# A change to a kernel

A Trainium2 kernel in raw Bass. Each change is traced through the code before it is run; then its result is given, and at the end why.

## The inputs

From the reference program:

~~~python
D_MODEL = 1024
BATCH = 1
SEQ = 512
DEPTH = 1
MLA_HEADS = 8
MLA_NOPE = 64
MLA_ROPE = 32
MLA_V = 64
MLA_Q_LORA = 512
MLA_KV_LORA = 256
DIL_HEADS = 8
DIL_HEAD_DIM = 64
DIL_PATTERNS = ((128, 1), (512, 4), (2048, 16))
DIL_WIDTH = DIL_HEADS * DIL_HEAD_DIM
MIX_WIDTH = MLA_HEADS * MLA_V + DIL_WIDTH
IN_COLS = MLA_Q_LORA + MLA_KV_LORA + MLA_ROPE + 3 * DIL_WIDTH
SPLITS = (MLA_Q_LORA,
          MLA_Q_LORA + MLA_KV_LORA,
          MLA_Q_LORA + MLA_KV_LORA + MLA_ROPE,
          MLA_Q_LORA + MLA_KV_LORA + MLA_ROPE + DIL_WIDTH,
          MLA_Q_LORA + MLA_KV_LORA + MLA_ROPE + 2 * DIL_WIDTH)
D_FF = 2816
CONV_WIDTH = 3
ROPE_THETA = 10000.0
EPS = 1e-6
Q_BLOCK = 128
NEG_INF = -1e30
DEPTH_2 = 2
MIX_WIDTH_2 = D_MODEL
DA_WIDTH = MIX_WIDTH_2 // 2
SC_WIDTH = MIX_WIDTH_2 // 4
LRU_WIDTH = MIX_WIDTH_2 - DA_WIDTH - SC_WIDTH
DA_HEAD_DIM = 64
DA_HEADS = DA_WIDTH // (2 * DA_HEAD_DIM)
NUM_BUCKETS = 32
MAX_DISTANCE = 128
SUBLN_EPS = 1e-5
SC_KERNEL = 3
def setup_inputs(seed=0):
    out = dict(first_inputs(seed))
    for name, value in second_inputs(seed + 1).items():
        if name != "x":
            out[name + "_2"] = value
    return out
def setup_inputs(seed=0):
    import zlib
    import numpy as np
    out = dict(_drawn_inputs(seed))
    spreads = {}
    factors = {'g_mix_norm': 5.883,
     'g_q_lat': 8.0,
     'g_kv_lat': 3.434,
     'g_mla_q_nope': 8.0,
     'g_mla_q_pe': 8.0,
     'g_mla_k_nope': 8.0,
     'g_mla_k_pe': 8.0,
     'g_dil_q': 8.0,
     'g_dil_k': 8.0,
     'b_conv': 4.054,
     'ffn1_norm_2': 4.244,
     'lam_k1_2': 5.199,
     'lam_k2_2': 8.0,
     'subln_gain_2': 20.081,
     'lru_conv_b_2': 113.392,
     'lru_ba_2': 200.0,
     'lru_bx_2': 200.0,
     'ffn2_norm_2': 6.284,
     'final_norm_2': 20.871,
     'lru_wa_2': 28.008,
     'lru_lambda_2': 25.312,
     'lru_conv_w_2': 8.0,
     'lru_wx_2': 8.0}
    for name, (base, spread) in spreads.items():
        noise = np.random.default_rng([zlib.crc32(name.encode()), seed]).standard_normal(out[name].shape)
        drawn = base * np.exp(spread * noise) if base else spread * noise
        out[name] = __import__('jax').numpy.asarray(drawn.astype(out[name].dtype))
    for name, factor in factors.items():
        out[name] = (out[name] * factor).astype(out[name].dtype)
    return out
~~~

## The kernel

This version passes the check below. Parts that the changes do not touch are left out, as marked.

~~~python
from contextlib import ExitStack
import math
import numpy as np
import concourse.bass as bass
from concourse import mybir
from concourse.alu_op_type import AluOpType as ALU
ACT = mybir.ActivationFunctionType
F32 = mybir.dt.float32
F32R = mybir.dt.float32r
I32 = mybir.dt.int32
P = 128
S = 512
# ... lines 13 to 70 left out
    at, n = {}, 0
# ... lines 72 to 74 left out
        at[name] = n
# ... lines 76 to 78 left out
    at, n = {}, 0
# ... lines 80 to 82 left out
        at[name] = n
        n += w
    return at, n
COL, NCOL = column_plan()
LCOL, NLCOL = layer_plan()
CONST = {name: n * P for n, name in enumerate(("ident", "ones", "perm64", "permq"))}
QAT = {3: (0, 0, 0), 2: (1, 0, 512), 0: (1, 384, 896), 1: (2, 0, 1024)}
KAT = {0: (0, 0, 0), 1: (1, 0, 512), 3: (1, 384, 896), 2: (2, 0, 1024)}
Q_ORDER = (3, 2, 0, 1)
# ... lines 92 to 94 left out
MAP_ROWS = {(0, 0): ((3, 1), slice(1, 4, 2)), (0, 1): ((3,), slice(3, 4)), (1, 0): ((2, 0), slice(0, 3, 2)), (1, 1): ((1, 2, 0), slice(0, 3))}
PACKED = 1280
# ... lines 97 to 107 left out
    def inc(self, kind, *step, by=1):
        if kind not in self.sems:
            self.sems[kind] = self.ctx.enter_context(self.nc.semaphore("s_" + kind))
        self.count[kind] = self.count.get(kind, 0) + by
        if self.built:
            assert self.value[step] == (kind, self.count[kind]), (kind, step)
        else:
            assert step not in self.value, step
            self.value[step] = (kind, self.count[kind])
        return self.sems[kind], by
    def land(self, kind, *step):
        return self.inc(kind, *step, by=16)
    def at(self, *step):
        if not self.built:
            return None, 0
        kind, v = self.value[step]
        return self.sems[kind], v
# ... lines 125 to 129 left out
def build(nc, wstream, ada_in, x_in, pos_in, cols_in, layer_in, const_in, strip_in, bucket_in, rel_in, lru_in, y_out):
    scratch = nc.dram_tensor("bias_by_distance", (8, 640), F32, kind="Internal").ap()
    strips_dram = nc.dram_tensor("bias_strips", (8, P, S), F32, kind="Internal").ap()
    with ExitStack() as ctx:
        sig = Signals(nc, ctx)
        inc, land, at = sig.inc, sig.land, sig.at
# ... lines 136 to 151 left out
        def region(name, tile, shape, dt=F32):
            return place(name, shape, dt, big + int(tile * TILE))
# ... lines 154 to 161 left out
        sel = place("sel", [P, 250])
# ... lines 163 to 168 left out
        stat = [place(f"stat{s}", [P, 16]) for s in range(4)]
        ps = ctx.enter_context(nc.psum_tensor("ps", [P, 8, S], F32))
        early = region("early", 0, [P, ADA_EARLY, UB, P])
        c32 = region("c32", 33.25, [P, DT, 32])
        part = [region(f"part{i}", 42 + 0.5 * i, [P, 2 * P]) for i in range(4)]
        lat_hi, lat_lo = region("lat_hi", 0, [P, 4, S], F32R), region("lat_lo", 4, [P, 4, S], F32R)
        zq, zk = region("zq", 0, [P, 4, S]), region("zk", 4, [P, 4, S])
        kpe = region("kpe", 8, [P, S])
        qn, qp, kn = region("qn", 17, [P, 4, S]), region("qp", 21, [P, 2, S]), region("kn", 4, [P, 4, S])
        qt, kt_ = region("qt", 9, [P, 8, S]), region("kt", 17, [P, 8, S])
        mla_out = [(region(f"mla_hi{i}", 9 + 2 * i, [P, S], F32R), region(f"mla_lo{i}", 10 + 2 * i, [P, S], F32R)) for i in range(4)]
        vt, zv = region("vt", 25, [P, 4, S]), region("zv", 17, [P, 4, S])
        sin_dil, cos_dq, cos_dk = (region(name, 29 + n, [P, S]) for n, name in enumerate(("sin_dil", "cos_dq", "cos_dk")))
        strip_row = region("strip_row", 32, [P, S])
        kv_hi, kv_lo = region("kv_hi", 33, [P, 2, S], F32R), region("kv_lo", 35, [P, 2, S], F32R)
        angles = [region("angle_dil", 34, [P, S]), region("angle_mla", 35, [P, S])]
        pos_i, rel = region("pos_i", 36, [1, S], I32), region("rel", 33, [32, 8])
        sin_mla, cos_q, cos_k = (region(name, 37 + n, [P, S]) for n, name in enumerate(("sin_mla", "cos_q", "cos_k")))
        onehot, dist = region("onehot", 38, [32, 2 * 640]), region("dist", 25, [8, 640])
        E = [region(f"E{s}", 33 + 2.5 * s, [P, PACKED]) for s in range(2)]
# ... lines 189 to 198 stand in the diff
            return up_hi if u == N_UP else whi[u % 2]
        def lo_of(u):
            return up_lo if u == N_UP else wlo[u % 2]
        def by_heads(w):
            return w[:].rearrange("p b n -> p (b n)").rearrange("p (k e n) -> p k e n", k=2, e=2)
        def of_heads(w):
            return w[:].rearrange("p b n -> p (b n)").rearrange("p (k h e d) -> p k h e d", k=2, h=8, e=2)
        SEL_Z, SEL_P, SEL_PE, SEL_LQ, SEL_LKV, ROW_R, ROW_ONE = 0, 34, 55, 72, 89, 217, 233
        TURN_GAIN = own[:, 4:6]
        KV_EPS, Q_EPS = own[0:10, 1:2], own[0:17, 2:3]
        def acc(a):
# ... lines 210 to 217 stand in the diff
            return w[:].rearrange("p (k h) n -> p k h n", k=4)[:, :, :, lo:lo + n]
        QUERY_PARTS = ((0, 256, 0, 64), (256, 384, 64, 32))
        z2 = region("z2", 0, [P, FT, S])
        EE = [[region(f"EE{h}{m}", 22 + 5 * h + 2.5 * m, [P, PACKED]) for m in range(2)] for h in range(2)]
        PT2 = region("PTT", 32, [P, PACKED])
        vtok2 = region("vtok2", 34.5, [P, 4, P])
        strip2 = [[region(f"strip{h}{m}", 35.5 + 2 * h + m, [P, S]) for m in range(2)] for h in range(2)]
        otok = tmp[0]
        W = [region(f"W{n}", 39.5 + n, [P, S]) for n in range(4)] + [tmp[3]]
        def C(name, w=P):
            return const[:, CONST[name]:CONST[name] + w]
# ... lines 229 to 232 left out
        def bank(b, m=P, n=S, lo=0):
            return ps[lo:lo + m, b, 0:n]
# ... lines 235 to 242 left out
        def ffn_gain(f, j):
            if f == "c":
                return col("ffn1_0", j)
            return lcol(int(f[1]), "mix" if f[0] == "1" else "next", j)
# ... lines 247 to 251 left out
        def tiny(h, n):
            at_ = 28 * (h % 2) + 4 * n
            return sel[:, at_:at_ + 4]
# ... lines 255 to 258 left out
        KEYS = [("kn", j) for j in range(4)]
# ... lines 260 to 263 left out
        SUMS_AFTER = {("qn", 1): 8, ("qn", 2): 9, ("kn", 2): 10}
# ... lines 265 to 270 left out
        def source(t):
# ... lines 272 to 276 left out
            if kind in ("qn", "kn"):
                return (qn if kind == "qn" else kn)[:, n, :], P, None, None, None
            return (zq if n < 4 else zk)[:, n % 4, :], P, None, cos_dq if n < 4 else cos_dk, sin_dil
        def pe_program(pe):
# ... lines 281 to 296 left out
            def total(b, key):
                pe.matmul(bank(b), C("ones"), rstd[:], start=True, stop=True).then_inc(*inc("total", "total", key))
            def total_last(key, last):
                pe.wait_ge(*at("added", key, DT - 2))
                pe.wait_ge(*at(last, 3))
                pe.matmul(bank(6), C("ones"), rstd[:], start=True, stop=False)
                pe.wait_ge(*at("x_sq", key, DT - 1))
                pe.matmul(bank(6), C("ones"), sq[1][:], start=False, stop=True).then_inc(*inc("total", "total", key))
            def ada_rows(a):
# ... lines 306 to 309 left out
                for kt in range(DT):
                    g = 32 * (kt % 4)
                    ins = pe.matmul(ps[g:g + 32, ROW_BANK[k % 2], 0:2 * P], c32[:, kt, :], early[:, a, 2 * kt:2 * kt + 2, :].rearrange("p b n -> p (b n)"),
# ... lines 313 to 339 left out
            pe.matmul(bank(1), C("ones")[0:1, :], tmp[1][0:1, :], start=True, stop=True).then_inc(*inc("pos", "pos"))
# ... lines 341 to 379 left out
            pe.matmul(ps[0:8, 1, 0:128], rel[:], onehot[:, 512:640], start=True, stop=True).then_inc(*inc("dist_mm", "dist_mm"))
# ... lines 381 to 388 left out
            pe.wait_ge(*at("sel"))
# ... lines 390 to 428 left out
            def statistics(t):
                n = NORMED.index(t)
                pe.wait_ge(*at("tile", t))
                if t == "pe":
                    ins = pe.matmul(bank(3), sel[0:96, SEL_PE:SEL_PE + P], sq[n % 2][0:96, :], start=False, stop=False)
                elif t[0] == "qn":
                    w = SEL_Z + 16 - 2 * t[1]
                    ins = pe.matmul(bank(3), sel[:, w:w + P], sq[n % 2][:], start=False, stop=False)
                elif t[0] == "qp":
                    w = SEL_P + 4 - 4 * t[1]
                    ins = pe.matmul(bank(3), sel[:, w:w + P], sq[n % 2][:], start=False, stop=(t[1] == 1))
                elif t[0] == "kn":
                    w = SEL_Z + 16 - 2 * t[1]
                    ins = pe.matmul(bank(2), sel[:, w:w + P], sq[n % 2][:], start=False, stop=(t[1] == 3))
                else:
                    w = SEL_Z + 16 - 2 * t[1]
                    pe.wait_ge(*at("sin", ("qp", 0)))
                    ins = pe.matmul(bank(7), sel[:, w:w + P], sq[n % 2][:], start=(t[1] == 0), stop=(t[1] == 7))
                ins.then_inc(*inc("stat", "stat", t))
            def turn(t):
# ... lines 449 to 454 left out
                elif t[0] == "qp":
# ... lines 456 to 458 left out
            def scale(t, b, *free):
                for step in free:
# ... lines 461 to 464 left out
                elif t == "pe":
                    pe.wait_ge(*at("r", "q"))
                    ins = pe.matmul(bank(b, 96), rows_4[:, 192:288], r_of["q"][:], start=True, stop=True)
                elif t[0] == "qn":
                    ins = pe.matmul(bank(b), rows[:, P * t[1]:P * t[1] + P], r_of["q"][:], start=True, stop=True)
                elif t[0] == "qp":
                    ins = pe.matmul(bank(b), rows_4[:, P * t[1]:P * t[1] + P], r_of["q"][:], start=True, stop=True)
                elif t[0] == "kn":
# ... lines 473 to 478 left out
            def head_scores(h, *free):
                for step in free:
                    pe.wait_ge(*at(*step))
                pe.wait_ge(*at("head", ("kn", h // 2)))
                pe.wait_ge(*at("k_pe"))
                if h > 0:
                    pe.wait_ge(*at("top", h - 1))
                for i in Q_ORDER:
                    b, off, _ = QAT[i]
                    ins = pe.matmul(ps[:, b, off:off + P * (i + 1)], qt[0:96, h, P * i:P * (i + 1)], kt_[0:96, h, 0:P * (i + 1)], start=True, stop=True)
                ins.then_inc(*inc("scores", "scores", h))
            def pair_scores(p, step):
                if step == 0:
                    pe.wait_ge(*at("head", ("z", p - 4)))
                    pe.wait_ge(*at("head", ("z", p)))
# ... lines 494 to 496 left out
                for e, i in MAP_STEP[step]:
                    b, off = MAP_AT[e, i]
                    lo, w = 64 * e, P * (i + 1)
                    ins = pe.matmul(ps[:, b, off:off + w], zq[lo:lo + 64, p - 4, P * i:w], zk[lo:lo + 64, p - 4, 0:w], start=True, stop=True)
                ins.then_inc(*inc("scores", "pair_scores", p, step))
            def head_values(h):
                pe.wait_ge(*(at("values_ok", h // 2) if h < 8 else at("tile", ("z", 8 + (h - 8) // 2))))
                if h:
                    pe.wait_ge(*at("turned", h - 1, 1))
                src = vt[:, h // 2, :] if h < 8 else zv[:, (h - 8) // 2, :]
                for j in range(4):
                    ins = pe.transpose(ps[:, 4, P * j:P * (j + 1)], src[:, P * j:P * (j + 1)], C("ident"))
# ... lines 509 to 515 stand in the diff
                    elif b == 1 and h % 2 == 0:
                        pe.wait_ge(*at("vtok", h))
                    else:
                        pe.wait_ge(*(at("turned", h - 1, 2 - b) if h else at("head", ("kn", 2))))
                    for j in range(4):
                        if KAT[j][0] == b:
                            for i in range(j, 4):
# ... lines 523 to 557 stand in the diff
                    pe.wait_ge(*at("lo", u))
                for step in free:
                    pe.wait_ge(*at(*step))
                for kt in range(4 * half, 4 * half + 4):
                    ins = mm3(bank(b), u % 2, kt * 2 + m, P, ahi[:, kt, :], alo[:, kt, :], kt == 0, kt == DT - 1)
                if half:
                    ins.then_inc(*(inc("unit", "unit", u) if m else inc("tile_mm", "z_mm", j)))
            product("pe")
# ... lines 566 to 568 left out
            for n, t in enumerate(PROJECTED):
# ... lines 570 to 582 left out
                if t == ("v", 2):
                    scale(("qn", 1), 0, ("head", "pe"))
                    scale(("qn", 2), 1, ("head", ("qn", 0)))
            z_half(0, 0, 6, ("sin", ("qp", 1)))
            scale(("qn", 3), 0, ("head", ("qn", 1)))
            scale(("qp", 0), 1, ("head", ("qn", 2)))
            z_half(0, 1, 6)
            scale(("qp", 1), 0, ("head", ("qn", 3)))
            statistics(("z", 0))
            scale("rms", 1, ("head", ("qp", 0)))
            scale(("kn", 0), 3)
            z_half(1, 0, 6, ("moved", ("z", 0)))
            scale(("kn", 1), 5, ("tile", ("v", 2)))
            z_half(1, 1, 6)
            scale(("kn", 2), 3, ("head", ("kn", 0)))
            scale(("kn", 3), 5, ("head", ("kn", 1)))
            head_scores(0, ("values_ok", 3), ("head", ("qp", 1)))
            statistics(("z", 1))
# ... lines 601 to 608 stand in the diff
                z_half(h + 2, 1, 6)
                if h:
                    head_turn(h, (2,))
                else:
                    head_turn(h, (0, 1))
                if h < 7:
                    head_scores(h + 1)
                if h == 0:
                    head_turn(h, (2,))
                if h < 6:
                    statistics(("z", h + 2))
                elif h == 6:
# ... lines 621 to 634 stand in the diff
            pair_scores(4, 1)
            z_half(11, 1, 6)
            scale(("z", 5), 7, ("head", ("z", 1)))
            def wo_part(c, kts):
                u = N_WO + c // 4
                if kts[0] == 0:
                    pe.wait_ge(*at("lo", u))
                    pe.wait_ge(*(at("x_part", c - 1) if c else at("tile", ("z", 11))))
                    pe.wait_ge(*at("out_lo", 3))
# ... lines 644 to 647 left out
            def wo_rest(c, kts, *free):
                u = N_WO + 2 + c // 4
                pe.wait_ge(*at("lo", u))
                for step in free:
# ... lines 652 to 656 left out
            for p in range(4, 8):
# ... lines 658 to 661 left out
                if p < 6:
                    scale(("z", p - 2), 7, ("head", ("z", p + 1)))
# ... lines 664 to 669 left out
                else:
                    wo_rest(0, (0, 1, 2), ("pair_top", 7, 1), ("out_lo", 6))
                wo_part(c + 1, (0, 1))
                head_turn(2 * p + 1, (0, 1))
                if p < 6:
                    scale(("z", p + 2), 7, ("head", ("z", p - 2)))
                wo_part(c + 1, (2, 3))
                head_turn(2 * p + 1, (2,))
                pair_mix(p)
# ... lines 679 to 685 left out
            for c in range(4):
                wo_rest(c, (3,), ("out_lo", 7))
            for c in range(4, 8):
                wo_rest(c, range(4), {4: ("turned", HEADS - 1, 2), 5: ("turned", HEADS - 1, 1), 6: ("out_lo", 7), 7: ("head", ("z", 7))}[c])
# ... lines 690 to 734 left out
            def layer(l):
# ... lines 736 to 760 left out
                def scores(h, step):
# ... lines 762 to 771 left out
                    ins.then_inc(*inc("scores", "scores2", l, h, step))
# ... lines 773 to 779 left out
                def turn(h, banks, *free):
                    for step in free:
                        pe.wait_ge(*at(*step))
                    for b in banks:
                        pe.wait_ge(*(at("turned2", l, h, 0) if b == 2 else at("prob2", l, h)))
                        for j in range(4):
                            if KAT[j][0] == b:
                                for i in range(j, 4):
                                    src, to = QAT[i][2] + P * j, KAT[j][1] + P * (i - j)
                                    ins = pe.transpose(ps[:, (3, 4, 3)[b], to:to + P], EE[h % 2][0][:, src:src + P], C("ident"))
                        ins.then_inc(*inc("turn", "turn2", l, h, b))
                def mix(h):
# ... lines 792 to 794 left out
                    for i in range(4):
                        if i < 3:
                            pe.wait_ge(*at("turned2", l, h, i))
                        for j in range(i + 1):
                            src = KAT[j][2] + P * (i - j)
                            ins = pe.matmul(ps[:, 5, P * i:P * (i + 1)], PT2[:, src:src + P], vtok2[:, j, :], start=(j == 0), stop=(j == i))
                    ins.then_inc(*inc("mix", "mix2", l, h))
                def features(h):
                    pe.wait_ge(*at("otok", l, h))
                    for i in range(4):
                        ins = pe.transpose(ps[:, 5, P * i:P * (i + 1)], otok[:, P * i:P * (i + 1)], C("ident"))
                    ins.then_inc(*inc("features", "features", l, h))
# ... lines 807 to 914 left out
        def act_program(act):
            def split(u):
                act.wait_ge(*at("raw", AT[UNITS[u]]))
                if u == N_UP:
                    act.wait_ge(*at("pair_mix", 7))
                elif u >= 2:
                    act.wait_ge(*at("unit", u - 2))
                act.activation(hi_of(u)[:], raw[AT[UNITS[u]] % 2][:], ACT.Copy).then_inc(*inc("hi", "hi", u))
# ... lines 923 to 929 left out
            def residual(name, gain, sum_key, banks_done, j0=0):
                for m in range(2 if gain else 0):
                    j = j0 + m
                    act.wait_ge(*at(name, j))
                    if gain:
                        if j == 0 and banks_done:
                            act.wait_ge(*at(*banks_done))
                        act.activation(ahi[:, j, :], x[:, j, :], ACT.Copy, scale=gain(j)).then_inc(*inc("a_hi", "a_hi", sum_key, j))
# ... lines 938 to 970 left out
            def ada_copy(a):
                k = EARLY.index(a)
                act.wait_ge(*at("ada_rows", a))
                act.activation(part[k % 4][:], ps[:, ROW_BANK[k % 2], 0:2 * P], ACT.Copy).then_inc(*inc("ada_copy", "ada_copy", a))
# ... lines 975 to 1026 left out
            def latent(kind, j, b, hi, gain, u=None):
                if u is not None:
                    act.wait_ge(*at("unit", u))
                act.activation(hi[:, j, :], bank(b), ACT.Copy, scale=col(gain, j)).then_inc(*inc("lat_hi", "lat_hi", kind, j))
# ... lines 1031 to 1045 left out
            def split_queries(g):
# ... lines 1047 to 1049 left out
                for n, (a, b, lo, w) in enumerate(QUERY_PARTS):
                    act.activation(by_tile(whi[u % 2])[:, :, a:b].rearrange("p k (h d) -> p k h d", h=4),
                                   of_queries(raw[AT["qb", g] % 2], lo, w), ACT.Copy).then_inc(*inc("hi", *(("hi", u) if n else ("hi_q", u))))
# ... lines 1053 to 1056 left out
            def squares(t, rows, b):
                n = NORMED.index(t)
                if n >= 2:
                    act.wait_ge(*at("stat", NORMED[n - 2]))
# ... lines 1061 to 1063 left out
            def projected(t):
                b = projected_bank(t)
                act.wait_ge(*(at("unit", UNIT_ENDS[t]) if t in UNIT_ENDS else at("tile_mm", t)))
                if t[0] == "v":
                    act.activation(vt[:, t[1], :], bank(b), ACT.Copy).then_inc(*inc("tile", "tile", t))
                else:
                    tile, rows, _, _, _ = source(t)
                    act.activation(tile, bank(b, rows), ACT.Copy)
                    squares(t, rows, b)
            def z_out(j, b):
                u = UNIT["z", 6 + j - j % 2]
                act.wait_ge(*(at("unit", u) if j % 2 else at("z_mm", j)))
                if j < 8:
                    act.activation((zq if j < 4 else zk)[:, j % 4, :], bank(b), ACT.Copy)
# ... lines 1078 to 1082 left out
                    for r in range(4):
                        w, to = slice(32 * r, 32 * r + 32), 32 * (r ^ 1)
                        ins = act.activation(tmp[n % 2][to:to + 32, :], ps[w, b, :], ACT.Copy, scale=TURN_GAIN[w, j // 4:j // 4 + 1])
                    ins.then_inc(*inc("moved", "moved", ("z", j)))
                else:
                    act.activation(zv[:, j - 8, :], bank(b), ACT.Copy).then_inc(*inc("tile", "tile", ("z", j)))
            def head_seed(kind, b, n, bias):
                out = seed_of[kind]
                act.wait_ge(*at("r_clear", kind))
                act.wait_ge(*at("stat", {"q": ("qp", 1), "kv": ("kn", 3), "z": ("z", 7)}[kind]))
                act.activation(out[0:n, :], ps[0:n, b, :], ACT.Ln, bias=bias).then_inc(*inc("head_seed", "head_log", kind))
                act.wait_ge(*at("head_log", kind))
                act.activation(out[0:n, :], out[0:n, :], ACT.Exp, scale=-0.5).then_inc(*inc("head_seed", "head_seed", kind))
            def split_kv():
                act.wait_ge(*at("raw", AT["kvb", 0]))
                act.wait_ge(*at("unit", N_KVB - 2))
                for kt in range(2):
                    for e in range(2):
                        act.activation(by_heads(whi[N_KVB % 2])[:, kt, e, :].rearrange("p (h d) -> p h d", h=8),
                                       of_heads(raw[AT["kvb", 0] % 2])[:, kt, :, e, :], ACT.Copy).then_inc(*inc("hi", *(("hi", N_KVB) if kt and e else ("hi_kv", kt, e))))
            for t in PROJECTED:
# ... lines 1104 to 1108 left out
                if t == ("kn", 0):
                    act.wait_ge(*at("own"))
                    head_seed("q", 3, 17, Q_EPS)
                if t == ("kn", 1):
# ... lines 1113 to 1116 left out
            z_out(1, 6)
            def head_exp(h):
                act.wait_ge(*at("top", h))
                st, e = stat[h % 2], E[h % 2]
                for i in Q_ORDER:
                    w = slice(QAT[i][2], QAT[i][2] + P * (i + 1))
                    ins = act.activation(e[:, w], e[:, w], ACT.Exp, bias=st[:, 4 + i:5 + i], accum_out=st[:, 8 + i:9 + i])
                ins.then_inc(*inc("exp", "exp", h))
# ... lines 1125 to 1143 stand in the diff
                    st, maps = stat_pair(p, e), E_pair[p][e]
                    for i in MAP_ROWS[step, e][0]:
                        w = slice(QAT[i][2], QAT[i][2] + P * (i + 1))
# ... lines 1147 to 1153 stand in the diff
            for h in range(8):
                if h % 2 == 0 and h:
                    pair_out(h // 2 - 1)
                if h % 2:
                    split(9 + h // 2)
                if h == 0:
                    z_out(h + 2, 6)
                head_turned(h)
# ... lines 1162 to 1166 left out
                elif h < 7:
# ... lines 1168 to 1201 left out
            def convolved(f, i, m, off):
# ... lines 1203 to 1208 left out
                elif off == 0:
# ... lines 1210 to 1212 left out
            def feed_forward(f, sum_key, gain, root_key=None):
                for i in range(HALF):
# ... lines 1215 to 1230 left out
                    for m in range(2):
                        act.wait_ge(*at("product" if f == "c" else "up_out", f, i, m))
                        act.activation(hhi[:, 2 * i + m, :], tmp[m][:], ACT.Copy).then_inc(*inc("h_hi", "h_hi", f, 2 * i + m))
# ... lines 1234 to 1240 left out
            def layer(l):
# ... lines 1242 to 1247 left out
                def exp(h, step):
                    act.wait_ge(*at("top2", l, h, step))
                    for m in range(2):
                        st, e = stat[2 * (h % 2) + m], EE[h % 2][m]
# ... lines 1252 to 1254 left out
                    ins.then_inc(*inc("exp", "exp2", l, h, step))
                def values(h):
# ... lines 1257 to 1259 left out
                    act.activation(vtok2[:], ps[:, 4, :].rearrange("p (j d) -> p j d", j=4), ACT.Copy).then_inc(*inc("vtok", "vtok2", l, h))
                def turned(h):
                    if h > 0:
                        act.wait_ge(*at("mix2", l, h - 1))
                    for b, w, to in ((0, 512, 0), (1, 512, 512), (2, 256, 1024)):
                        act.wait_ge(*at("turn2", l, h, b))
                        act.activation(PT2[:, to:to + w], ps[:, (3, 4, 3)[b], 0:w], ACT.Copy).then_inc(*inc("turned", "turned2", l, h, b))
# ... lines 1267 to 1278 left out
                def head_out(h):
                    act.wait_ge(*at("features", l, h))
                    act.activation(mixed_parts(h)[0], bank(5), ACT.Copy, scale=lsmall[l][:, 6:7]).then_inc(*inc("mixed_hi", "mixed_hi", l, h))
                def split_mixed(n):
                    act.wait_ge(*at("mixed", l, n))
                    act.activation(mixed_parts(n)[0], z2[:, MIXED_AT[n], :], ACT.Copy).then_inc(*inc("mixed_hi", "mixed_hi", l, n))
# ... lines 1285 to 1306 left out
                def conv_in(f):
                    act.wait_ge(*at("conv_p", l, f))
                    act.activation(z2[:, 16 + f, :], z2[:, 18 + f, :], ACT.Copy, scale=lcol(l, "sc_w", 4 + f)).then_inc(*inc("sc_1", "sc_1", l, f))
# ... lines 1310 to 1380 left out
        def dve_program(dve):
# ... lines 1382 to 1583 left out
            for l in range(LAYERS):
# ... lines 1585 to 1592 left out
                dve.reciprocal(a[:, 14:16], a[:, 14:16]).then_inc(*inc("decay", "decay_r", l))
# ... lines 1594 to 1621 left out
            def head_root(kind, b, n, bias):
                y, t, r = seed_of[kind][0:n, :], newton[0:n, :], r_of[kind]
                dve.wait_ge(*at("head_seed", kind))
                dve.wait_ge(*at("stat", {"q": ("qp", 1), "kv": ("kn", 3), "z": ("z", 7)}[kind]))
# ... lines 1626 to 1633 left out
            def head(t, b):
                dve.wait_ge(*at("scale", t))
                tile, rows, _, _, _ = source(t)
                if t[0] in ("qn", "kn"):
                    if t[0] == "kn":
                        dve.wait_ge(*at("head", ("qp", 1)))
                    out, n = (qt, 0) if t[0] == "qn" else (kt_, 2)
                    for e in range(2):
                        w = slice(64 * e, 64 * e + 64)
                        ins = dve.scalar_tensor_tensor(out[0:64, 2 * t[1] + e, :], tile[w], gains[w, n:n + 1], ps[w, b, :], ALU.mult, ALU.mult)
                elif t[0] == "qp":
                    dve.wait_ge(*at("roped", t))
                    for i in range(4):
                        w = slice(32 * i, 32 * i + 32)
                        ins = dve.tensor_tensor(qt[64:96, 4 * t[1] + i, :], tile[w], ps[w, b, :], ALU.mult)
# ... lines 1649 to 1651 left out
                ins.then_inc(*inc("head", "head", t))
# ... lines 1653 to 1670 left out
            head("pe", 0)
            head(("qn", 0), 1)
            head(("qn", 1), 0)
            head_root("kv", 2, 10, KV_EPS)
            head(("qn", 2), 1)
            head(("qn", 3), 0)
            head(("qp", 0), 1)
            head(("qp", 1), 0)
# ... lines 1679 to 1683 left out
            head(("kn", 0), 3)
            split(8)
            head(("kn", 1), 5)
            head(("kn", 2), 3)
            head(("kn", 3), 5)
            def head_top(h):
                dve.wait_ge(*at("scores", h))
# ... lines 1691 to 1694 left out
                st = stat[h % 2]
                for i in Q_ORDER:
                    b, off, to = QAT[i]
                    w = P * (i + 1)
                    dve.tensor_tensor_reduce(out=E[h % 2][:, to:to + w], in0=ps[:, b, off:off + w], in1=strip_row[:, S - w:S],
                                             scale=96.0 ** -0.5, scalar=-3e38, op0=ALU.add, op1=ALU.max,
                                             accum_out=st[:, i:i + 1]).then_inc(*inc("row_max", "row_max", h, i))
                dve.wait_ge(*at("row_max", h, Q_ORDER[-1]))
                dve.tensor_scalar(st[:, 4:8], st[:, 0:4], -1.0, None, ALU.mult).then_inc(*inc("top", "top", h))
            def pair_top(p, step):
# ... lines 1705 to 1707 left out
                elif step == 0:
                    dve.wait_ge(*at("turn", 2 * p - 3, 2))
                for e in range(2):
                    st, maps = stat_pair(p, e), E_pair[p][e]
                    for i in MAP_ROWS[step, e][0]:
                        b, off = MAP_AT[e, i]
                        w, to = P * (i + 1), QAT[i][2]
                        ins = dve.tensor_tensor_reduce(out=maps[:, to:to + w], in0=ps[:, b, off:off + w], in1=strip_row[:, S - w:S],
                                                       scale=64.0 ** -0.5, scalar=-3e38, op0=ALU.add, op1=ALU.max, accum_out=st[:, i:i + 1])
                    ins.then_inc(*inc("row_max", "row_max_p", p, step, e))
                for e in range(2):
                    st, at_ = stat_pair(p, e), MAP_ROWS[step, e][1]
                    dve.wait_ge(*at("row_max_p", p, step, e))
                    ins = dve.tensor_scalar(st[:, 4:8][:, at_], st[:, 0:4][:, at_], -1.0, None, ALU.mult)
                ins.then_inc(*inc("top", "pair_top", p, step))
            def pair_norm(p):
                for e in range(2):
                    st, maps = stat_pair(p, e), E_pair[p][e]
                    dve.wait_ge(*at("pair_exp", p, 1, e))
                    dve.reciprocal(st[:, 12:16], st[:, 8:12]).then_inc(*inc("row_r", "row_r", 2 * p + e))
                    dve.wait_ge(*at("row_r", 2 * p + e))
                    for i in Q_ORDER:
# ... lines 1730 to 1755 stand in the diff
                if h == 6:
                    head_root("z", 7, 16, EPS[0:16])
# ... lines 1758 to 1772 stand in the diff
            head(("z", 1), 7)
            split(13)
            pair_top(4, 1)
            head(("z", 5), 7)
            pair_norm(4)
            def x_wo(c):
                j, u = c % 8, N_WO + c // 4
# ... lines 1780 to 1786 left out
            for p in range(4, 8):
# ... lines 1788 to 1794 left out
                if p < 6:
                    head(("z", p - 2), 7)
# ... lines 1797 to 1801 left out
                if p < 6:
                    head(("z", p + 2), 7)
# ... lines 1804 to 1888 left out
            def layer(l):
# ... lines 1890 to 1898 left out
                def top(h, step):
# ... lines 1900 to 1903 left out
                    for m in range(2):
                        if step == 0:
                            dve.wait_ge(*at("strip2", l, h, m))
                        st, e = stat[2 * slot + m], EE[slot][m]
                        for i in MAP_ROWS[step, m][0]:
                            b, off = MAP_AT[m, i]
                            w, to = P * (i + 1), QAT[i][2]
# ... lines 1911 to 1913 left out
                    for m in range(2):
                        st, at_ = stat[2 * slot + m], MAP_ROWS[step, m][1]
# ... lines 1916 to 1918 left out
                def prob(h):
# ... lines 1920 to 1923 left out
                    dve.reciprocal(st1[:, 12:16], st1[:, 8:12]).then_inc(*inc("row_sum_r", "row_sum_r2", l, h))
# ... lines 1925 to 1938 left out
                def sub_scale(h):
# ... lines 1940 to 1948 left out
                    if h > 0:
                        dve.wait_ge(*at("features", l, h - 1))
                    dve.tensor_tensor(otok[:].rearrange("p (i d) -> p i d", i=4), ps[:, 5, :].rearrange("p (i d) -> p i d", i=4),
                                      tiny(h, SCALE).unsqueeze(2).broadcast_to([P, 4, P]), ALU.mult).then_inc(*inc("otok", "otok", l, h))
# ... lines 1953 to 2095 left out
        def pool_program(pool):
# ... lines 2097 to 2101 left out
            pool.memset(sel[:], 0.0).then_inc(*inc("constants", "sel_clear"))
# ... lines 2103 to 2107 left out
            pool.memset(sel[0:64, SEL_Z + 16:SEL_Z + 17], 1.0 / 64).then_inc(*inc("constants", "sel_low"))
            pool.wait_ge(*at("sel_low"))
            for i in range(4):
                pool.memset(sel[32 * i:32 * i + 32, SEL_P + 12 + i:SEL_P + 13 + i], 1.0 / 32).then_inc(*inc("constants", "sel_p", i))
                pool.wait_ge(*at("sel_p", i))
            pool.memset(sel[64:P, SEL_Z + 17:SEL_Z + 18], 1.0 / 64)
            pool.memset(sel[64:96, SEL_PE + 16:SEL_PE + 17], 1.0 / 32).then_inc(*inc("constants", "sel"))
            pool.wait_ge(*at("sel"))
            pool.wait_ge(*at("const"))
            pool.tensor_tensor(own[0:10, 3:4], C("ident")[0:10, 8:9], C("ident")[0:10, 9:10], ALU.add).then_inc(*inc("constants", "own_a"))
            pool.wait_ge(*at("own_a"))
            pool.tensor_tensor(sel[:, ROW_ONE:ROW_ONE + 17], C("ident")[:, 0:17], C("ident")[:, 32:49], ALU.add).then_inc(*inc("constants", "row_one"))
            pool.tensor_scalar(KV_EPS, own[0:10, 3:4], 1e-6 - 1e-12, 1e-12, ALU.mult, ALU.add)
            pool.tensor_scalar(Q_EPS, C("ident")[0:17, 16:17], 1e-6 - 1e-12, 1e-12, ALU.mult, ALU.add).then_inc(*inc("constants", "own"))
# ... lines 2122 to 2136 left out
            for r in range(4):
                w, at_ = slice(32 * r, 32 * r + 32), COL["g_dq"]
# ... lines 2139 to 2151 left out
            pool.wait_ge(*at("head", ("qp", 1)))
            pool.dma_start(kt_[64:96, :, :], kpe[64:96, :].unsqueeze(1).broadcast_to([32, 8, S])).then_inc(*land("d_kpe", "k_pe"))
            for j in range(8):
                if j == 5:
                    pool.wait_ge(*at("scores", 5))
# ... lines 2157 to 2228 left out
        for program, engine in programs:
# ... lines 2230 to 2293 left out
def constants():
    ident = np.eye(P)
# ... lines 2296 to 2378 left out
~~~

## The check

Each version is built for the chip and then run in the instruction-level simulator with its race detector on. The run must end, and the outputs must be finite and agree with the reference within bounds. A version can fail by a data race, a semaphore race, a deadlock, NaN or inf, wrong values, a read of memory that it has not written, or a refusal by the build. The simulator fills memory that was never written with NaN and refuses most reads of bytes that still belong to an earlier tile. The race detector takes semaphore waits and drains, with what follows from them, as order. Queue order serves between TensorE's matmuls and transposes, except in the row-tile case below; on another engine it does not order a compute instruction's write after an earlier compute instruction's read, whatever the distance. It also counts as data races, when nothing orders them, two engines on one PSUM bank and 32-partition quadrant, reads included; two matmuls from different row tiles of one tiling mode into one bank and quadrant; and two Pool instructions in which different Q7 cores both read or both write the same 16 partitions, the cores being counted from each operand's start partition. A wait on an engine's compute instruction covers its earlier compute instructions. Most reads of SBUF or PSUM bytes last written under another tensor's name are refused, padding included.

## Change 1, to the kernel above

~~~diff
--- before.py
+++ after.py
@@ -189,10 +189,15 @@
         PT, vtok = region("PT", 38, [P, PACKED]), region("vtok", 40.5, [P, 4, P])
         E_pair = {p: E if p % 2 else [region(f"EX{p}{e}", 24 + 2.5 * e, [P, PACKED]) for e in range(2)] for p in range(4, 8)}
         PT_pair = (PT, region("PT_odd", 29, [P, PACKED]))
+        PT_low, PT_high, PT_rest = region("PT_low", 17, [P, 1024]), region("PT_high", 22, [P, 1024]), region("PT_rest", 43.5, [P, 256])
+        def turned_map(h, at_, w):
+            if h % 2 and h < 8:
+                return PT_rest[:, at_ - 1024:at_ - 1024 + w] if at_ >= 1024 else (PT_high if h == 7 else PT_low)[:, at_:at_ + w]
+            return PT_pair[h % 2][:, at_:at_ + w]
         seed_of = {"q": region("seed_q", 40, [17, S]), "kv": rstd, "z": region("seed_z", 21, [16, S])}
         r_of = {"q": region("r_q", 40, [P, S], F32R), "kv": place("r_kv", [P, S], F32R, at_rstd), "z": region("r_z", 21, [P, S], F32R)}
         rows, rows_4 = region("rows", 41.5, [P, 16 * 64], F32R), region("rows_4", 24, [P, 9 * 32], F32R)
-        otok1, newton = region("otok1", 8, [P, S]), region("newton", 23, [17, S])
+        newton = region("newton", 23, [17, S])
         turn_by = {"q": region("turn_q", 41, [P, P]), "k": region("turn_k", 41.25, [P, P])}
         up_hi, up_lo = region("up_hi", 33, [P, UB, P], F32R), region("up_lo", 37, [P, UB, P], F32R)
         def hi_of(u):
@@ -210,8 +215,6 @@
             return (sq if a >= 20 else tmp[2:4])[BY_DVE.index(a) % 2]
         def stat_pair(p, e):
             return stat[2 * (1 - p % 2) + e]
-        def row_r(p):
-            return sel[:, ROW_R + 8 * (p % 2):ROW_R + 8 * (p % 2) + 8]
         def by_tile(w):
             return w[:, 0:12, :].rearrange("p (k t) n -> p k (t n)", k=4)
         def of_queries(w, lo, n):
@@ -509,7 +512,7 @@
                 ins.then_inc(*inc("values", "values", h))
             def head_turn(h, banks):
                 maps = E[h % 2] if h < 8 else E_pair[h // 2][h % 2]
-                pe.wait_ge(*(at("exp", h) if h < 8 else at("norm", h)))
+                pe.wait_ge(*at("norm", h))
                 for b in banks:
                     if b == 2:
                         pe.wait_ge(*at("turned", h, 0))
@@ -523,35 +526,15 @@
                                 src, to = QAT[i][2] + P * j, KAT[j][1] + P * (i - j)
                                 ins = pe.transpose(ps[:, (3, 4, 3)[b], to:to + P], maps[:, src:src + P], C("ident"))
                     ins.then_inc(*inc("turn", "turn", h, b))
-            def head_mix(h, *free):
-                e = h % 2
-                for step in free:
-                    pe.wait_ge(*at(*step))
-                pe.wait_ge(*at("vtok", h - e))
-                if e == 0 and h:
-                    pe.wait_ge(*at("out_lo", h // 2 - 1))
-                for i in range(4):
-                    if i < 3:
-                        pe.wait_ge(*at("turned", h, i))
-                    lo = P * i + 64 * e
-                    for j in range(i + 1):
-                        src = KAT[j][2] + P * (i - j)
-                        ins = pe.matmul(ps[:, 5, lo:lo + 64], PT[:, src:src + P], vtok[:, j, 64 * e:64 * e + 64], start=(j == 0), stop=(j == i))
-                ins.then_inc(*inc("mix", "mix", h))
             def pair_mix(p):
                 pe.wait_ge(*at("vtok", 2 * p))
-                pe.wait_ge(*at("out_lo", p - 1))
+                pe.wait_ge(*(at("out_lo", p - 1) if p else at("head", ("kn", 3))))
                 for j, b in ((0, 0), (1, 1), (3, 1), (2, 2)):
                     pe.wait_ge(*at("turned", 2 * p + 1, b))
                     src, w = KAT[j][2], S - P * j
                     for e in range(2):
-                        ins = pe.matmul(ps[64 * e:64 * e + 64, 5, P * j:S], vtok[:, j, 64 * e:64 * e + 64], PT_pair[e][:, src:src + w], start=(j == 0), stop=(j == 2))
+                        ins = pe.matmul(ps[64 * e:64 * e + 64, 5, P * j:S], vtok[:, j, 64 * e:64 * e + 64], turned_map(2 * p + e, src, w), start=(j == 0), stop=(j == 2))
                 ins.then_inc(*inc("mix", "pair_mix", p))
-            def pair_features(p):
-                pe.wait_ge(*at("otok", p))
-                for i in range(4):
-                    ins = pe.transpose(ps[:, 5, P * i:P * (i + 1)], otok1[:, P * i:P * (i + 1)], C("ident"))
-                ins.then_inc(*inc("features", "pair_features", p))
             def z_half(j, half, b, *free):
                 u, m = UNIT["z", 6 + j - j % 2 if j < 8 else 6 + j - j % 2], j % 2
                 if half == 0:
@@ -601,8 +584,6 @@
             head_values(0)
             for h in range(8):
                 z_half(h + 2, 0, 6, ("moved", ("z", h + 1)) if h < 7 else ("tile", ("z", 8)))
-                if h % 2 == 0 and h:
-                    pair_features(h // 2 - 1)
                 if h:
                     pe.wait_ge(*at("mod", 10 + h))
                     head_turn(h, (0, 1))
@@ -621,14 +602,16 @@
                     scale(("z", 0), 7)
                 else:
                     scale(("z", 4), 7, ("head", ("z", 0)))
-                head_mix(h, *([("head", ("kn", 3))] if h == 0 else []))
+                if h % 2:
+                    pair_mix(h // 2)
+                else:
+                    pe.wait_ge(*at("turned", h, 2))
                 ada_sums(11 + h, 3, 0)
                 if h % 2 and h < 7:
                     head_values(h + 1)
             z_half(10, 0, 6, ("tile", ("z", 9)))
             pair_scores(4, 0)
             z_half(10, 1, 6)
-            pair_features(3)
             scale(("z", 1), 7, ("head", ("z", 4)))
             head_values(8)
             z_half(11, 0, 6, ("tile", ("z", 10)))
@@ -1125,19 +1108,21 @@
             def head_values(h):
                 act.wait_ge(*at("values", h))
                 if h:
-                    act.wait_ge(*(at("mix", h - 1) if h <= 8 else at("pair_mix", h // 2 - 1)))
+                    act.wait_ge(*at("pair_mix", h // 2 - 1))
                 act.activation(vtok[:], ps[:, 4, :].rearrange("p (j d) -> p j d", j=4), ACT.Copy).then_inc(*inc("vtok", "vtok", h))
             def head_turned(h):
-                if h == 9:
+                if h >= 2 and h != 9:
+                    act.wait_ge(*at("pair_mix", h // 2 - 1))
+                if h == 1:
+                    act.wait_ge(*at("scores", 1))
+                elif h == 7:
+                    act.wait_ge(*at("scores", 6))
+                    act.wait_ge(*at("r", "z"))
+                elif h == 9:
                     act.wait_ge(*at("roped", ("z", 7)))
-                elif h >= 10:
-                    act.wait_ge(*at("pair_mix", h // 2 - 1))
-                elif h >= 1:
-                    act.wait_ge(*at("mix", h - 1))
-                out = PT if h < 8 else PT_pair[h % 2]
                 for b, w, to in ((0, 512, 0), (1, 512, 512), (2, 256, 1024)):
                     act.wait_ge(*at("turn", h, b))
-                    act.activation(out[:, to:to + w], ps[:, (3, 4, 3)[b], 0:w], ACT.Copy).then_inc(*inc("turned", "turned", h, b))
+                    act.activation(turned_map(h, to, w), ps[:, (3, 4, 3)[b], 0:w], ACT.Copy).then_inc(*inc("turned", "turned", h, b))
             def pair_exp(p, step):
                 act.wait_ge(*at("pair_top", p, step))
                 for e in range(2):
@@ -1147,7 +1132,7 @@
                         ins = act.activation(maps[:, w], maps[:, w], ACT.Exp, bias=st[:, 4 + i:5 + i], accum_out=st[:, 8 + i:9 + i])
                     ins.then_inc(*inc("exp", "pair_exp", p, step, e))
             def pair_out(p):
-                act.wait_ge(*(at("pair_features", p) if p < 4 else at("pair_mix", p)))
+                act.wait_ge(*at("pair_mix", p))
                 act.activation(mla_out[p][0][:] if p < 4 else ahi[:, p, :], bank(5), ACT.Copy).then_inc(*inc("out_hi", "out_hi", p))
             head_values(0)
             head_exp(0)
@@ -1730,26 +1715,26 @@
                         w = slice(QAT[i][2], QAT[i][2] + P * (i + 1))
                         ins = dve.tensor_scalar(maps[:, w], maps[:, w], st[:, 12 + i:13 + i], None, ALU.mult)
                     ins.then_inc(*inc("norm", "norm", 2 * p + e))
-            def head_sum(h):
+            def head_norm(h):
+                st, maps = stat[h % 2], E[h % 2]
                 dve.wait_ge(*at("exp", h))
-                if h >= 4:
-                    dve.wait_ge(*at("otok", h // 2 - 2))
-                dve.reciprocal(row_r(h // 2).rearrange("p (i e) -> p e i", e=2)[:, h % 2, :], stat[h % 2][:, 8:12]).then_inc(*inc("row_r", "row_r", h))
-            def pair_otok(p):
-                dve.wait_ge(*at("mix", 2 * p + 1))
-                dve.wait_ge(*at("row_r", 2 * p + 1))
-                dve.wait_ge(*(at("pair_features", p - 1) if p else at("k_pe")))
-                dve.tensor_tensor(otok1[:].rearrange("p (g d) -> p g d", d=64), ps[:, 5, :].rearrange("p (g d) -> p g d", d=64),
-                                  row_r(p).unsqueeze(2).broadcast_to([P, 8, 64]), ALU.mult).then_inc(*inc("otok", "otok", p))
+                dve.reciprocal(st[:, 12:16], st[:, 8:12]).then_inc(*inc("row_r", "row_r", h))
+                dve.wait_ge(*at("row_r", h))
+                for i in Q_ORDER:
+                    w = slice(QAT[i][2], QAT[i][2] + P * (i + 1))
+                    ins = dve.tensor_scalar(maps[:, w], maps[:, w], st[:, 12 + i:13 + i], None, ALU.mult)
+                ins.then_inc(*inc("norm", "norm", h))
             def pair_out(p):
                 hi, lo = mla_out[p] if p < 4 else (ahi[:, p, :], alo[:, p, :])
                 dve.wait_ge(*at("out_hi", p))
                 dve.tensor_tensor(lo[:] if p < 4 else lo, bank(5), (hi[:] if p < 4 else hi).bitcast(F32), ALU.subtract).then_inc(*inc("out_lo", "out_lo", p))
             head_top(0)
             sine(("z", 1))
+            head_norm(0)
             ada_acc(11)
             for h in range(8):
                 if h:
+                    head_norm(h)
                     ada_out(10 + h, 3, 0)
                 if h % 2 == 0 and h:
                     pair_out(h // 2 - 1)
@@ -1758,15 +1743,12 @@
                 ada_acc(12 + h)
                 if h % 2:
                     split(9 + h // 2)
-                head_sum(h)
                 if h < 7:
                     head_top(h + 1)
                 if h < 6:
                     sine(("z", h + 2))
                 else:
                     head(("z", 4 * (h - 6)), 7)
-                if h % 2:
-                    pair_otok(h // 2)
             ada_out(18, 3, 0)
             pair_top(4, 0)
             pair_out(3)
~~~

### Trace

1. Inventory.
 - Regions: PT_low (17, 1024 floats), PT_high (22, 1024), PT_rest (43.5, 256) and `turned_map` are added. otok1 (tile 8) and `row_r` (columns of sel) go.
 - PE: `head_turn` always waits norm. `head_mix` and `pair_features` go. `pair_mix(p)` serves p=0..3 in bank 5. Even heads get a bare wait on turned(h,2).
 - ACT: `head_values`, `head_turned` and `pair_out` get other waits, and the turned copies get other destinations.
 - DVE: `head_sum` and `pair_otok` go. `head_norm` writes stat columns 12:16 and E in place.

2. Sizes. Regions such as kt_ = [P,8,S] at 17 with vt at 25 show one tile as 512 floats. PT_low is 17..19, PT_high 22..24 and PT_rest 43.5..44. part3, [P,256] at 43.5, already ends at 44, so the area does not grow. rows ends at 43.5.

3. Do the indices in `turned_map` fit? ACT writes (0,512), (512,512) and (1024,256). For an odd h<8 the first two go to PT_low or PT_high at 0:1024, and the third to PT_rest 0:256. `pair_mix` reads with KAT: j=0 at 0 w=512, j=1 at 512 w=384, j=3 at 896 w=128, j=2 at 1024 w=256. No read straddles 1024; 896+128 ends exactly there.

4. Is PT_low free at head 1? Tiles 17 and 18 are kt_ heads 0 and 1. `act.wait_ge(*at("scores", 1))` comes after PE's last read of both. Scores themselves wait k_pe and head kn 0, and kn heads wait head qp 1, so the older qn reads and the Pool DMA are behind as well. Head 2 of kt_ is tile 19, outside. Closed.

5. PT_low at heads 3 and 5: the wait is pair_mix(0) and pair_mix(1), each the last reader of the previous odd map. Then zv begins at 17: `z_out(8)` writes tile 17 and `z_out(9)` tile 18. z8 waits z_mm 8, issued by PE in iteration 6 after pair_mix(2), which read head 5's map. PE matmuls complete in program order, as the Trainium skill states for TensorE, so the overwrite is ordered. Head 7 must avoid tile 17, and it does.

6. PT_high at head 7: tiles 22, 23 are kt_ heads 5, 6 and newton at 23. The waits are pair_mix(2), scores 6 and r z. `head_root("z")` runs at h == 6 on DVE and uses newton; its inner lines are left out, but r is its product. r_z at 21 and EX40 at 24 are untouched. PT_rest was last used by head 5 and pair_mix(2) covers that; for head 1 its earlier owner is part3, long consumed.

7. Even maps in PT: head 2 waits pair_mix(0), 4 pair_mix(1), 6 pair_mix(2), 8 pair_mix(3). Head 9 keeps roped z7 and writes PT_odd, first used there. Heads 10 and 11 wait pair_mix(4). vtok: `head_values(2)` waits pair_mix(0), the last vtok reader. Fine.

8. Does `pair_mix` see complete even maps? It waits turned(2p+1,b) only. Head 2p's copies are earlier on ACT, and a wait on a compute instruction covers its engine's earlier compute instructions.

9. PSUM bank 5. For p=0 the wait is head kn 3, the DVE reader of bank 5's scale. For p=1..3 it is out_lo(p-1), which follows out_hi(p-1). Outputs 64e:64e+64 occupy distinct quadrants for e=0,1; j=0 starts over all 512 columns, later j add to subranges. All contraction is over 128 partitions, so there are no different row tiles.

10. PSUM bank 3: turn b=0 and b=2 use it, and `ada_sums(11 + h, 3, 0)` writes it. The old head_mix carried the wait turned(h,2). On even heads the bare `pe.wait_ge(*at("turned", h, 2))` replaces it; on odd heads the `(2, 2)` entry does. The next turn in bank 3 waits mod 10+h. Closed.

11. `head_norm(h)`. It waits exp h, reciprocates 8:12 into 12:16, waits row_r, then scales four disjoint QAT slices. Is the rewrite of 12:16 at h+2 ordered after the scalar reads at h? norm(h+2) waits exp(h+2), which waits top(h+2), a DVE increment issued after norm(h). Yes. The same chain orders ACT's new sums in 8:12 after the reciprocal. E rewritten by `head_top(h+2)`: its first lines, 1691 to 1694, are left out; E needed protection from the head h turns already, and any wait on those turns now includes norm(h). For pair 5, `turn(7,2)` is printed.

12. Arithmetic. Each query row is scaled before transposition, so turned maps are [key, query], and vtok^T times them gives [64 features, queries]. Head e lands on partitions 64e, the layout which the old otok1 transposes produced, with the same 1/sum. mla_out receives bank 5 directly. mla_out[p] lies over qt heads 2p and 2p+1, whose scores precede pair_mix(p).

13. Cycles at the start. DVE: head_top(0), sine z1, head_norm(0). exp(0) needs values(0), which PE issues before any turn. PE turn 0 waits norm 0, then scores 1 follows; DVE reaches head_top(1) after norm(0). ACT head_turned(1) waits scores 1, issued in PE iteration 0. No cycle.

14. Middle: in PE iteration 3, pair_mix(1) needs out_lo(0), DVE iteration 2, which needs ACT pair_out(0) at its h=2, which needs pair_mix(0) in PE iteration 1. In order. norm(3) needs exp(3), whose top was issued in DVE iteration 2. The exact place of head_exp in ACT is left out, but it had to precede head_turned before too.

15. End: norm(7) follows DVE head z0 of iteration 6; its scale is issued by PE in iteration 6, before turn 7. head_turned(7) needs r z from DVE iteration 6; PE's own scale z0 in iteration 6 needs that too. pair_mix(3) precedes pair_out(3) and head_values(8), so no loop forms.

16. Names and semaphores. norm keys 0..7 join 8..15, row_r likewise; all come from DVE in order. mix holds pair_mix keys once each. Printed uses of otok1, row_r(), mix h and pair_features are removed; left-out lines cannot be checked. The otok1 waits on k_pe guarded tile 8 only, no longer written here.

17. Weighing. The riskiest new access is head 7's copy into PT_high over kt_ heads 5, 6 and newton, closed by the waits on scores 6 and `at("r", "z")`. Next is zv over PT_low, closed by z_mm 8 following pair_mix(2). No fault is found in the printed lines; the remaining doubt lies in left-out waits. The forecast is a pass.

Verdict before the run: it passes the check (chance of passing: 84 in 100).

### Result

The version passed the check. It also gave the right result on a Trainium2 chip.

## Why change 1 passed

A near version failed with a data race:

~~~text
PsumBankConflict: PSUM bank conflict (core 0): Activation READ(ps) and the earlier PE WRITE(ps) both use PSUM bank 3, partitions 0-31, and nothing orders them: the earlier instruction is PE instruction #516 and engine Activation is only synchronized with PE instructions through #513.
Prior Instruction I-3768 :  PE Matmult out=[dt.float32@ps_set+1537:[[4096, 128], [1, 1]]] in=[dt.float32@const_60_set+128:[[512, 128], [1, 1]], dt.float32@tmp3_79_set+128:[[512, 128], [1, 128]]] start_tensor_calc=True stop_tensor_calc=True tile_size=(128, 128) tile_position=(0, 0)  update:S[s_ada_mm]++1
[cut]
~~~

From that version to this one:

~~~diff
--- before.py
+++ after.py
@@ -198,5 +198,5 @@
         r_of = {"q": region("r_q", 40, [P, S], F32R), "kv": place("r_kv", [P, S], F32R, at_rstd), "z": region("r_z", 21, [P, S], F32R)}
         rows, rows_4 = region("rows", 41.5, [P, 16 * 64], F32R), region("rows_4", 24, [P, 9 * 32], F32R)
-        otok1, newton = region("otok1", 8, [P, S]), region("newton", 23, [17, S])
+        newton = region("newton", 23, [17, S])
         turn_by = {"q": region("turn_q", 41, [P, P]), "k": region("turn_k", 41.25, [P, P])}
         up_hi, up_lo = region("up_hi", 33, [P, UB, P], F32R), region("up_lo", 37, [P, UB, P], F32R)
@@ -216,6 +216,4 @@
         def stat_pair(p, e):
             return stat[2 * (1 - p % 2) + e]
-        def row_r(p):
-            return sel[:, ROW_R + 8 * (p % 2):ROW_R + 8 * (p % 2) + 8]
         def by_tile(w):
             return w[:, 0:12, :].rearrange("p (k t) n -> p k (t n)", k=4)
@@ -607,4 +605,6 @@
                 if h % 2:
                     pair_mix(h // 2)
+                else:
+                    pe.wait_ge(*at("turned", h, 2))
                 ada_sums(11 + h, 3, 0)
                 if h % 2 and h < 7:
~~~

The easiest place to break is PSUM bank 3 on even heads. `head_turn(h, (2,))` transposes into `(3, 4, 3)[b]`, which is bank 3 for b=2, and ACT's `head_turned(h)` copies it out after `at("turn", h, 2)`. PE then reaches `ada_sums(11 + h, 3, 0)`, which writes bank 3 as well.

The removed `head_mix` waited on `turned(h, i)` for i = 0, 1, 2 on every head. `pair_mix` runs only on odd heads and waits on `turned(2 * p + 1, b)`, so even heads would have had nothing there. The added `pe.wait_ge(*at("turned", h, 2))` puts ACT's copy before the sums.

The near version lacks that line. Its message names a PE matmul into `ps_set+1537`, which is bank 3, column 1 (3 x 512 = 1536), updating `s_ada_mm`. It conflicts with an Activation read of bank 3, and Activation is synchronized with PE only through #513, while the write is #516. The read is likely the b=2 copy of an even head; the message does not name the head.

The deciding rule is in the PSUM page of the Trainium skill and in the message: two engines on one bank and quadrant need an order, whatever columns they touch. This version passed the simulator and also gave the right result on the chip. The near version on the chip: not run.

The trace in hindsight. The forecast was right. Step 10 decided it: it found `ada_sums` in bank 3, the wait lost with `head_mix`, and the bare wait that replaces it. Step 17 ranked head 7's copy into `PT_high` as the riskiest access, while the near run shows the bank 3 wait to be essential; step 10's closing line stands.

Step 6's "long consumed" for part3, step 11's cover for the E rewrite, and step 15's statement that the z0 scale needs r z rested on left-out lines, as did the place of `head_exp` in step 14 and the unseen uses in step 16. The passing run settles these for the checker, and the chip gave the right result.

To carry over. When per-head matmuls that also waited for a PSUM copy-out are merged into one step per pair, check the heads that no longer run that step: the next PE write to the same bank and quadrant must still be ordered after the other engine's copy, by a wait on it or on something that covers it.
